# A change to a kernel

A Trainium2 kernel in raw Bass. Each change is traced through the code before it is run; then its result is given, and at the end why.

## The inputs

From the reference program:

~~~python
D_MODEL = 1024
BATCH = 1
SEQ = 2048
DEPTH = 1
DEC_BATCH = 8
DEC_SEQ = 4
PAST_LEN = 16384
PAGE_SIZE = 128
W_A = D_MODEL // 2
HGRN_EXPAND = 128
H_A = W_A // HGRN_EXPAND
DK = HGRN_EXPAND
DV = W_A // H_A
CHUNK = 32
W_B = D_MODEL // 2
POOL_WINDOWS = (2, 4, 8, 16)
N_POOL_GROUPS = len(POOL_WINDOWS)
G_B = W_B // N_POOL_GROUPS
POOL_BUF = max(POOL_WINDOWS) - 1
D_IN = 4 * W_A + 2 * W_B + 2 * D_MODEL
EPS = 1e-6
kernel_name = 'hgrn2_pool_gated_hybrid_step'
_drawn_inputs = setup_inputs
def setup_inputs(seed: int = 0) -> dict:
    key = jax.random.key(seed)
    ks = jax.random.split(key, 14)
    nrm = lambda k, s: jax.random.normal(k, s, jnp.float32)
    return {
        'x_prompt': nrm(ks[0], (BATCH, SEQ, D_MODEL)),
        'x_sample': nrm(ks[1], (DEC_BATCH, DEC_SEQ, D_MODEL)),
        'state_hgrn': 0.5 * nrm(ks[2], (DEPTH, DEC_BATCH, H_A, DK, DV)),
        'state_pool': nrm(ks[3], (DEPTH, DEC_BATCH, POOL_BUF, W_B)),
        'norm_g': 1.0 + 0.02 * nrm(ks[4], (DEPTH, D_MODEL)),
        'w_in': nrm(ks[5], (DEPTH, D_MODEL, D_IN)) * D_MODEL ** -0.5,
        'lb_logits': 0.1 * nrm(ks[6], (DEPTH + 1, W_A)),
        'hgrn_norm_g': 1.0 + 0.02 * nrm(ks[7], (DEPTH, DV)),
        'w_proj_a': nrm(ks[8], (DEPTH, W_A, D_MODEL)) * W_A ** -0.5,
        'w_pool': nrm(ks[9], (DEPTH, N_POOL_GROUPS, G_B, G_B)) * G_B ** -0.5,
        'pool_scale': 1.0 + 0.1 * nrm(ks[10], (DEPTH, W_B)),
        'w_proj_b': nrm(ks[11], (DEPTH, W_B, D_MODEL)) * W_B ** -0.5,
        'w_out': nrm(ks[12], (DEPTH, D_MODEL, D_MODEL)) * D_MODEL ** -0.5,
        'final_norm_g': 1.0 + 0.02 * nrm(ks[13], (D_MODEL,)),
    }
def setup_inputs(seed=0):
    import zlib
    import numpy as np
    out = dict(_drawn_inputs(seed))
    spreads = {}
    factors = {}
    for name, (base, spread) in spreads.items():
        noise = np.random.default_rng([zlib.crc32(name.encode()), seed]).standard_normal(out[name].shape)
        drawn = base * np.exp(spread * noise) if base else spread * noise
        out[name] = __import__('jax').numpy.asarray(drawn.astype(out[name].dtype))
    for name, factor in factors.items():
        out[name] = (out[name] * factor).astype(out[name].dtype)
    return out
~~~

## The kernel

This version passes the check below. Parts that the changes do not touch are left out, as marked.

~~~python
from contextlib import ExitStack
import numpy as np
import concourse.bass as bass
from concourse import mybir
F32 = mybir.dt.float32
F32R = mybir.dt.float32r
U32 = mybir.dt.uint32
ALU = mybir.AluOpType
ACT = mybir.ActivationFunctionType
P = 128
D = 1024
KD = D // P
SEQ = 2048
NB, NT = 8, 4
SAMPLE = NB * NT
T = 416
TILES = (SEQ + SAMPLE) // T
H = 4
G = 4
CHUNK = 32
NG = 3
PT = T - SAMPLE
BUF = 15
WINDOWS = (2, 4, 8, 16)
# ... lines 25 to 33 left out
UNITS += [(kind, g) for g in range(G) for kind in "ub"]
# ... lines 35 to 49 left out
MEANS_SPLIT = {19 + 2 * g: g for g in range(G)}
# ... lines 51 to 55 left out
for _s in range(NU):
    for _h in range(H):
        if _s == 4 * _h + 12:
# ... lines 59 to 65 stand in the diff
B5_USES.append(("yssq", 0))
C_NG, C_GN, C_PS, C_FG, C_LB = 0, 8, 9, 13, 21
# ... lines 68 to 75 left out
KJ = 4
DQ, DG, DR0, DR1, DK, C_FAC = 0, 4, 5, 8, 10, 14
TAIL = [slice(0, T // 2), slice(T // 2, T)]
RC_FIRST = G + 1
YNORM = 4
def step_kernel(nc, xT, w_all, consts, w_pool, s_in, buf_in, yT, sp_out, pp_out, ss_out, ps_out):
    with ExitStack() as ctx:
        start = (int(nc.sbuf_base) + 63) // 64 * 64
        top = [start]
        def put(name, shape, dt=F32, at=None, parts=P):
            size = 4 * int(np.prod(shape))
            if at is None:
                at = top[0]
                top[0] += (size + 31) // 32 * 32
            return nc.alloc_sbuf_tensor_at(name, [parts, *shape], dt, offset=at)
        def region(size):
            at = top[0]
            top[0] += (size + 31) // 32 * 32
            return at
        B = 4 * T
# ... lines 96 to 106 left out
        def pad(name, shape):
            assert 4 * int(np.prod(shape)) <= BS - B
            return put(name, shape, F32, pads.pop())
# ... lines 110 to 119 left out
        hg = [r1 + i * B for i in range(16)] + [r2 + i * B for i in range(8)] + [own, own + B]
        names = ["b", "d", "dl", "e1", "e2", "e4", "e30", "e31", "q20", "q21", "ga0", "ga1", "ga2", "os",
                 "osq", "rst", "og0", "og1", "sf0", "sf1", "qf0", "qf1", "kin0", "kin1", "vt", "logf"]
        buf = {n: put("h_" + n, [T], F32, at) for n, at in zip(names, hg)}
        sf = [buf["sf0"], buf["sf1"]]
        qf = [buf["qf0"], buf["qf1"]]
        kin = [buf["kin0"], buf["kin1"]]
        ga = [buf["ga0"], buf["ga1"], buf["ga2"]]
# ... lines 128 to 133 stand in the diff
        r3 = region(10 * B + 128)
        gA = [put(f"gA{i}", [T], F32, r3 + a * B) for i, a in enumerate((0, 2, 4))]
# ... lines 136 to 141 left out
        bg = [put("bg0", [T], F32, bg_own), put("bg1", [T], F32, r3 + 4 * B), put("bg2", [T], F32, r3 + 5 * B)]
# ... lines 143 to 155 left out
        sql = {n: put(f"sql_{n}", [T], F32R, at) for n, at in (("head", hg[names.index("osq")]), ("x", xacc_at),
# ... lines 157 to 160 left out
        s0 = [put(f"s0_{i}", [NB, P], F32, at) for i, at in enumerate((r3 + 4 * 4 * P, y_at + (KD + 5) * BS))]
        snew = [put(f"snew{i}", [NB, P], F32, at) for i, at in enumerate((r3 + 4 * B, xr_at + 4 * NB * P))]
        ktm_at = region(4 * 4 * P)
        ktm = put("ktm", [4, P], F32, ktm_at)
        ks = put("ks", [P], F32R, ktm_at + 3 * 4 * P)
        so_at = [r3 + 7 * B, xr_at + 2 * 4 * NB * P]
        so = [put(f"so{i}", [2, P], F32, at) for i, at in enumerate(so_at)]
        vs = [put(f"vs{i}", [P], F32R, at + 2 * 4 * P) for i, at in enumerate(so_at)]
# ... lines 169 to 174 left out
        qr0 = put("qr0", [NG, 3, CHUNK])
        qr1 = put("qr1", [NG, 2, CHUNK])
        kj4 = put("kj4", [NG, 4, CHUNK])
        q4 = [put(f"q4_{i}", [NG, 4, CHUNK]) for i in range(2)]
        wph, wplo = put("wph", [G, P], F32R, kj_at), put("wplo", [G, P], F32R, kj_at + 4 * G * P)
        assert kj_at + 8 * G * P <= top[0]
        pooled_hi = [put(f"pooled_hi{i}", [T], F32R, hg[names.index(n)]) for i, n in enumerate(("e1", "e2"))]
        pooled_lo = [put(f"pooled_lo{i}", [T], F32R, hg[names.index(n)]) for i, n in enumerate(("e4", "e30"))]
        fac = put("fac", [NG, C_FAC])
        fset = put("fset", [NG, C_FAC])
# ... lines 185 to 190 stand in the diff
        exts_size = 4 * G * NB * (BUF + NT)
        pas_size = 4 * NB * (BUF + NT)
        exts = put("exts", [G, NB, BUF + NT], F32, xsq_at)
        pas = put("pas", [NB, BUF + NT], F32, xsq_at + exts_size)
        pbs = put("pbs", [NB, BUF + NT], F32, xsq_at + exts_size + pas_size)
        assert exts_size + 2 * pas_size <= 3 * B
        wpl = put("wpl", [G, P])
        cst = pad("cst", [C_N])
        smask = put("smask", [T])
        smask_s = pad("smask_s", [SAMPLE])
        cmask = put("cmask", [NG, P])
        cmask_s = pad("cmask_s", [NB, NT])
        bmask = pad("bmask", [NB])
        sel = [pad(f"sel{r}", [NB, NT]) for r in range(2)]
        ones = put("ones", [P], F32, sqh_at)
        ones_r = put("ones_r", [P], F32R)
        ident = put("ident", [P])
        lb = pad("lb", [8, H])
        eps_t = pad("eps_t", [1])
        rc = put("rc", [G, BUF])
        ptmp = pad("ptmp", [BUF])
        assert top[0] <= nc.sbuf_usable_end, (top[0], nc.sbuf_usable_end)
# ... lines 213 to 218 stand in the diff
        w_landed = [sem(f"w_landed{i}") for i in range(RAW)]
        w0_landed = [sem(f"w0_landed{i}") for i in range(EARLY - RAW)]
        x0_landed = [sem(f"x0_landed{i}") for i in range(4)]
        xin_landed, xres_landed, cst_landed = sem("xin_landed"), sem("xres_landed"), sem("cst_landed")
        wpl_landed = sem("wpl_landed")
        s0_landed, buf_landed = [sem(f"s0_landed{i}") for i in range(2)], sem("buf_landed")
        y_stored, snew_stored, ends_stored = sem("y_stored"), sem("snew_stored"), sem("ends_stored")
        acc_done, tk_done, sc_done = sem("acc_done"), sem("tk_done"), sem("sc_done")
        p_done, o_done, ssq_done, mix_done = sem("p_done"), sem("o_done"), sem("ssq_done"), sem("mix_done")
        xssq_done, yssq_done = sem("xssq_done"), sem("yssq_done")
        whi_made, sq_made, sg_made, sb_made = sem("whi_made"), sem("sq_made"), sem("sg_made"), sem("sb_made")
        logf_made, exp_made, osq_made, rst_made = sem("logf_made"), sem("exp_made"), sem("osq_made"), sem("rst_made")
        xsq_made, xrs_made, hhi_made = sem("xsq_made"), sem("xrs_made"), sem("hhi_made")
        yhi_made, mhi_made, ysq_made, yrs_made = sem("yhi_made"), sem("mhi_made"), sem("ysq_made"), sem("yrs_made")
        lbe_made = sem("lbe_made")
        wlo_made, kin_made, b_made, d_made = sem("wlo_made"), sem("kin_made"), sem("b_made"), sem("d_made")
        q_made, s_made, s0_copied, og_made = sem("q_made"), sem("s_made"), sem("s0_copied"), sem("og_made")
        t1_made, ylo_made, rc_used, pooled_made = sem("t1_made"), sem("ylo_made"), sem("rc_used"), sem("pooled_made")
        hist_kept, ybm_made, mlo_made = sem("hist_kept"), sem("ybm_made"), sem("mlo_made")
        h32_made, hlo_made, y_made, vms_made = sem("h32_made"), sem("hlo_made"), sem("y_made"), sem("vms_made")
# ... lines 239 to 251 stand in the diff
        b4_read, b5_read = sem("b4_read"), sem("b5_read")
        def first(t):
            return t == 0
        def rows(g, j):
            r = 3 - j if g == 1 else j
            return slice(r * CHUNK, (r + 1) * CHUNK)
        def nth(t, per, i):
            return t * per + (i + 1)
# ... lines 260 to 267 left out
        def b4_done(t, use, h):
            return nth(t, len(B4_USES), B4_USES.index((use, h))) + 1
        def b5_done(t, use, h):
            return nth(t, len(B5_USES), B5_USES.index((use, h)))
        def raw(t, n):
            return wraw0[n - RAW] if first(t) and RAW <= n < EARLY else wraw[n % RAW]
        def raw_landed(engine, t, n):
            if first(t) and n < RAW:
                engine.wait_ge(w_landed[n], 16)
            elif first(t) and n < EARLY:
                engine.wait_ge(w0_landed[n - RAW], 16)
            else:
                engine.wait_ge(w_landed[n % RAW], 16 * (t * (NU // RAW) + n // RAW))
        def s_value(t, last, h, i):
# ... lines 282 to 287 stand in the diff
        def pooled_value(t, last, g):
            return t * G + g + 1
        block = ctx.enter_context(nc.Block())
        @block.sync
        def _(sp):
# ... lines 293 to 305 left out
            def tile(t, last):
                for s in range(NU):
                    for h in range(H):
# ... lines 309 to 315 stand in the diff
                        sp.dma_start(wraw[n % RAW][:], w_all[n % NU]).then_inc(w_landed[n % RAW], 16)
                    if s == 29 and not last:
# ... lines 318 to 321 left out
                    if s == 6 and last:
                        sp.wait_ge(ysplit, t)
                        sp.dma_start(s0[0][:], s_in[0]).then_inc(s0_landed[0], 16)
                        sp.wait_ge(acc_done, t * NA)
# ... lines 326 to 333 stand in the diff
                            sp.wait_ge(o_done, nth(t, H, h))
                            sp.dma_start(s0[h][:], s_in[h + 2]).then_inc(s0_landed[h], 16)
# ... lines 336 to 341 left out
                if last:
                    sp.dma_start(sp_out, carry[:]).then_inc(ends_stored, 16)
                    sp.wait_ge(ybm_made, nth(t, G, G - 1))
                    sp.dma_start(pp_out, ext[:, :, PT:PT + BUF]).then_inc(ends_stored, 16)
# ... lines 346 to 353 left out
            def values_out(t, h):
                n = t * H + h
                sp.wait_ge(z_sem("i", h), z_done(t, "i", h))
                sp.wait_ge(vtm_landed, n * 32)
                for a in range(4):
# ... lines 359 to 364 stand in the diff
                sp.wait_ge(o_done, n)
                if last:
                    sp.wait_ge(vms_made, 2 * h)
                sp.dma_start(vtm[:, 0:NG, :], v_mem[0:PT].rearrange("(g p) v -> p g v", p=P)).then_inc(vtm_landed, 16)
                sp.dma_start(vtm[0:SAMPLE, 3, :], v_mem[PT:T]).then_inc(vtm_landed, 16)
# ... lines 370 to 377 left out
        def _(pe):
            def three(out, parts, k_rhs, first, final):
                (wh, wl), (xh, xl) = parts, k_rhs
                pe.matmul(out, wh, xh, start=first, stop=False)
                pe.matmul(out, wh, xl, start=False, stop=False)
                return pe.matmul(out, wl, xh, start=False, stop=final)
            def small(t, last, s):
                for h in range(H):
                    base = 4 * h
                    if s == base + 12:
                        pe.wait_ge(ssplit, nth(t, H, h))
# ... lines 389 to 402 stand in the diff
                        for g in range(NG):
                            after = [qr0[:, g].rearrange("p j n -> p (j n)"), qr1[:, g].rearrange("p j n -> p (j n)"),
                                     q2[h % 2][:, g * P + 3 * CHUNK:(g + 1) * P]]
                            for j in range(3):
                                at = g * P + j * CHUNK
                                pe.matmul(B4[rows(g, j), at + CHUNK:(g + 1) * P], e4[:, at:at + CHUNK],
                                          after[j], start=True, stop=True)
                            for j in (3, 0, 1, 2):
                                c = slice(g * P + j * CHUNK, g * P + (j + 1) * CHUNK)
                                pe.matmul(B4[rows(g, j), c], e2[:, c], e1[:, c], start=True, stop=True)
                        pe.matmul(B4[0:SAMPLE, PT:T], e2[:, PT:T], e1[:, PT:T], start=True,
# ... lines 414 to 421 stand in the diff
                        elif last:
                            pe.wait_ge(s_made, s_value(t, last, h - 1, NG + NB - 1))
                        else:
                            pe.wait_ge(s_made, s_value(t, last, h - 1, 3))
                        if last:
                            pe.wait_ge(so_made, h + 1)
                        for g in range(NG):
                            mm = pe.matmul(B6[:, g * P:(g + 1) * P], ktm[:, g, :], vtm[:, g, :], start=True, stop=True)
                        if not last:
                            mm = pe.matmul(B6[:, 3 * P:4 * P], ktm[:, 3, :], vtm[:, 3, :], start=True, stop=True)
                        mm.then_inc(p_done, 1)
# ... lines 433 to 441 stand in the diff
                if s in MIX_SLOT:
# ... lines 443 to 455 stand in the diff
                    pe.wait_ge(xsplit, t + 1)
# ... lines 457 to 466 stand in the diff
            def sample_states(t, h):
                pe.wait_ge(s0_landed[h % 2], 16 * (h // 2 + 1))
                if not h:
                    pe.wait_ge(ybm_made, t * G)
                else:
                    pe.wait_ge(s_made, s_value(t, True, h - 1, NG + NB - 1))
                for b in range(NB):
                    r, j = divmod(b, 4)
                    mm = pe.matmul(B6[j * CHUNK:(j + 1) * CHUNK, r * P:(r + 1) * P], q2[h % 2][:, PT:T],
                                   s0[h % 2][:, b, :], start=True, stop=True)
                mm.then_inc(so_done, 1)
            def y_squares(t, last):
# ... lines 479 to 482 left out
                else:
                    pe.wait_ge(ybm_made, nth(t, G, G - 1))
                    for bank, c in zip((B5, B6), TAIL):
                        pe.matmul(bank[:, c], ones_r[:], sqh[:, c], start=True, stop=False)
                        pe.matmul(bank[:, c], ones_r[:], sql["y"][:, c], start=False, stop=False)
                    for i, (bank, c) in enumerate(zip((B5, B6), TAIL)):
                        pe.wait_ge(tail_squared, i + 1)
                        pe.matmul(bank[:, c], ones_r[:].bitcast(F32), ysq[(KD - 1) % 2][:, c], start=False,
# ... lines 491 to 494 left out
            def outputs(t, last, h):
# ... lines 496 to 504 left out
                pe.wait_ge(s_made, s_value(t, last, h, NG - 1))
# ... lines 506 to 514 left out
                if last:
                    pe.wait_ge(smasks, SMASKS)
# ... lines 517 to 614 left out
        def _(act):
            def split(t, n):
                raw_landed(act, t, n)
                act.activation(whi[n % RING][:], raw(t, n)[:], ACT.Copy).then_inc(whi_made, 1)
# ... lines 619 to 631 left out
            def h_hi(value, k):
                act.wait_ge(h32_made, (value - 2) * KD + k + 1)
                act.activation(hhi[k][:], h32[k % 2][:], ACT.Copy).then_inc(hhi_made, 1)
            def sigmoid(t, kind, i, out, done):
                if first(t):
                    act.wait_ge(scaled, SCALED.index((kind, i)) + 1)
                else:
                    act.wait_ge(acc_done, acc_ready(t, kind, i))
# ... lines 640 to 645 stand in the diff
                act.activation(e3[h % 2][:], bc[:], ACT.Exp).then_inc(exp_made, 1)
                act.wait_ge(d_made, nth(t, 2 * H, 2 * h))
# ... lines 648 to 650 left out
                act.activation(e4[:], dl[:], ACT.Exp).then_inc(exp_made, 1)
            def high_rows(out, src, second):
                act.activation(out[0:SAMPLE], src, ACT.Copy)
                return act.activation(out[second * SAMPLE:(second + 1) * SAMPLE], src, ACT.Copy)
# ... lines 655 to 659 left out
            def tile(t, last):
                for s in range(NU):
# ... lines 662 to 666 left out
                    for h in range(H):
                        if s == 4 * h + 1:
                            sigmoid(t, "f", h, sf[h % 2], z_sem("f", h))
                        if s == 4 * h + 2:
# ... lines 671 to 691 stand in the diff
                        if s == 4 * h + 13:
                            act.wait_ge(og_made, nth(t, H, h))
                            act.activation(yhi[h][:], og[h % 2][:], ACT.Copy).then_inc(yhi_made, 1)
# ... lines 695 to 702 left out
                    for g in range(G):
                        if s == 17 + 2 * g and not first(t):
                            act.wait_ge(acc_done, acc_ready(t, "u", g))
                            act.wait_ge(hist_kept, t * G)
                            z = z_bank("u", g)
                            if last:
                                act.activation(ext[:, g, BUF:BUF + PT], z[:, 0:PT], ACT.Copy)
                                act.activation(exts[:, g, :, BUF:BUF + NT],
                                               z[:, PT:T].rearrange("p (b n) -> p b n", n=NT),
                                               ACT.Copy).then_inc(z_sem("u", g), 1)
                            else:
                                act.activation(ext[:, g, BUF:EXT], z[:, 0:T], ACT.Copy).then_inc(z_sem("u", g), 1)
                        if s == 18 + 2 * g:
                            if g == 3:
                                act.wait_ge(ylo_made, nth(t, 8, Y_ORDER.index(4)))
                            sigmoid(t, "b", g, bg[g % 3], sb_made)
                    if s == 20:
# ... lines 720 to 722 left out
                        act.activation(wph[:], wpl[:], ACT.Copy).then_inc(wph_made, 1)
                    if s in MEANS_SPLIT:
# ... lines 725 to 728 left out
                        if g >= 2:
                            act.wait_ge(mix_done, nth(t, G, g - 2))
                        act.activation(pooled_hi[g % 2][:], pooled[g % 2][:], ACT.Copy).then_inc(pmh_made, 1)
                    if s in MIX_SLOT:
                        g = MIX_SLOT[s]
                        act.wait_ge(ybm_made, nth(t, G, g))
                        act.activation(yhi[4 + g][:], bg[g % 3][:], ACT.Copy).then_inc(yhi_made, 1)
# ... lines 736 to 746 left out
                    if kind == "y":
                        act.wait_ge(merged, nth(t, KD, j))
                        act.activation(mhi[j][:], mA[j % 2][:], ACT.Copy).then_inc(mhi_made, 1)
# ... lines 750 to 753 left out
                if last:
# ... lines 755 to 760 left out
                    for i, (bank, c) in enumerate(zip((B5, B6), TAIL)):
                        act.wait_ge(tail_summed, i + 1)
                        act.activation(yrs[:, c], bank[:, c], ACT.Ln, bias=eps_t[:], scale=1.0 / D).then_inc(tail_read, 1)
                    for i, c in enumerate(TAIL):
                        act.wait_ge(tail_read, i + 1)
                        ins = act.activation(yrs[:, c], yrs[:, c], ACT.Exp, scale=-0.5)
                    ins.then_inc(yrs_made, 1)
# ... lines 768 to 813 left out
        def _(dve):
# ... lines 815 to 818 left out
            def values(t, h):
# ... lines 820 to 825 left out
                dve.transpose(vt[:, PT:T], z[:, PT:T]).then_inc(z_sem("i", h), 1)
# ... lines 827 to 843 left out
            def sums(t, last, h):
                dve.wait_ge(logf_made, nth(t, H, h))
                parts = [(0, PT, CHUNK, smask[:, 0:PT]), (PT, T, NT, smask_s[:])] if last else [(0, T, CHUNK, smask[:])]
                for lo, hi, n, mask in parts:
                    ins = dve.tensor_tensor_scan(bc[:, lo:hi], mask, logf[:, lo:hi], 0.0, ALU.mult, ALU.add)
                ins.then_inc(b_made, 1)
                dve.wait_ge(b_made, nth(t, H, h))
                for out, at, sign in ((dd, 0, 1), (dl, 1, -1)):
                    for lo, hi, n, _ in parts:
                        v = bc[:, lo:hi].rearrange("p (c n) -> p c n", n=n)
                        m = n // 2 if at == 0 else n - 1
# ... lines 855 to 857 left out
                        ins = dve.tensor_tensor(o, a, b, ALU.subtract)
                    ins.then_inc(d_made, 1)
            def queries(t, h):
                dve.wait_ge(z_sem("q", h), z_done(t, "q", h))
                dve.wait_ge(exp_made, nth(t, 4 * H, 4 * h))
                dve.tensor_tensor(q2[h % 2][:], qf[h % 2][:], e3[h % 2][:], ALU.mult).then_inc(q_made, 1)
# ... lines 864 to 866 left out
                for at, src in ((DQ + 1, d), (DR0 + 1, d[:, :, 1:3]), (DR1 + 1, d[:, :, 2:3]), (DK + 1, d[:, :, 3:0:-1])):
                    dve.tensor_copy(fac[:, :, at:at + src.shape[2]], src).then_inc(dq_made, 1)
                dve.wait_ge(dq_made, nth(t, 5 * H, 5 * h + 3))
                dve.tensor_tensor_scan(dec[:].rearrange("p g j -> p (g j)"), fac[:].rearrange("p g j -> p (g j)"),
# ... lines 871 to 876 stand in the diff
                                  ALU.mult).then_inc(q_made, 1)
            def chunk_decay(h):
                return e3[h % 2][:, 0:PT].rearrange("p (g j n) -> p g j n", g=NG, n=CHUNK)[:, :, :, CHUNK - 1]
            def scores(t, last, h):
                dve.wait_ge(sc_done, nth(t, H, h))
                dve.wait_ge(o_done, t * H + h)
                if h == 0:
                    dve.wait_ge(s_made, t * H * 4)
                dve.tensor_copy(s_all[:, 0, :], carry[:, h, :]).then_inc(s0_copied, 1)
                dve.copy_predicated(at_sb[:, 0:PT], cmask[:].bitcast(U32).rearrange("p a b -> p (a b)"),
                                    B4[:, 0:PT])
                out3, mask3 = (ats[0:SAMPLE, :], cmask_s[0:SAMPLE]) if last else (
# ... lines 889 to 895 stand in the diff
                def decayed(out, src, factors):
                    dve.tensor_tensor(out, src, factors.unsqueeze(len(src.shape) - 1).broadcast_to(list(src.shape)),
                                      ALU.mult).then_inc(kj_made, 1)
                decayed(qr0[:], q[:, :, 1:4, :], dec[:, :, DR0:DR0 + 3])
                decayed(qr1[:], q[:, :, 2:4, :], dec[:, :, DR1:DR1 + 2])
# ... lines 901 to 914 stand in the diff
                return dve.tensor_tensor(out[place * SAMPLE:(place + 1) * SAMPLE], src, out[0:SAMPLE].bitcast(F32),
                                         ALU.subtract)
# ... lines 917 to 925 stand in the diff
                if b == 0:
                    dve.wait_ge(s0_landed[h % 2], 16 * (h // 2 + 1))
                    if h == 1:
                        dve.wait_ge(y_stored, 16 * (TILES - 1))
                    if h:
                        dve.wait_ge(snew_stored, 16 * h)
                e = PT + b * NT + NT - 1
                dve.scalar_tensor_tensor(out=snew[min(h, 1)][:, b, :], in0=s0[h % 2][:, b, :], scalar=e3[h % 2][:, e:e + 1],
                                         in1=(B7, B6)[b // 4][:, (b % 4) * P:(b % 4 + 1) * P], op0=ALU.mult,
                                         op1=ALU.add).then_inc(s_made, 1)
            def means(t, last, g):
                w = WINDOWS[g]
                src, srcs = (pb, pbs) if g % 2 else (pa, pas)
                n = PT if last else T
# ... lines 940 to 942 left out
                if g >= 2:
                    dve.wait_ge(mix_done, nth(t, G, g - 2))
                dve.tensor_tensor(ptmp[:], src[:, BUF:2 * BUF], rc[:, g, :], ALU.mult).then_inc(ptmp_made, 1)
                dve.scalar_tensor_tensor(out=pooled[g % 2][:, BUF:n], in0=src[:, 2 * BUF:BUF + n], scalar=1.0 / w,
                                         in1=ext[:, g, 2 * BUF:BUF + n], op0=ALU.mult, op1=ALU.subtract)
                if last:
                    dve.scalar_tensor_tensor(
                        out=pooled[g % 2][:, PT:T].rearrange("p (b n) -> p b n", n=NT), in0=srcs[:, :, BUF:BUF + NT],
                        scalar=1.0 / w, in1=exts[:, g, :, BUF:BUF + NT], op0=ALU.mult, op1=ALU.subtract)
                dve.wait_ge(ptmp_made, nth(t, G, g))
                dve.tensor_tensor(pooled[g % 2][:, 0:BUF], ptmp[:], ext[:, g, BUF:2 * BUF],
                                  ALU.subtract).then_inc(pooled_made, 1)
                if not last:
                    dve.wait_ge(pooled_made, nth(t, G, g))
# ... lines 957 to 972 left out
            def tile(t, last):
                for s in range(NU):
# ... lines 975 to 987 left out
                            dve.memset(v[:].bitcast(F32), 0.0)
                    if s == YNORM - 2 and not first(t):
# ... lines 990 to 997 stand in the diff
                        elif not first(t):
                            dve.wait_ge(yssq_done, t)
# ... lines 1000 to 1004 left out
                    for h in range(H):
# ... lines 1006 to 1008 left out
                                              ALU.mult, ALU.add).then_inc(kin_made, 1)
                        if s == 4 * h + 2:
# ... lines 1011 to 1032 stand in the diff
                                dve.wait_ge(split_v, 2 * h + 1)
                                low_rows(v, vtm[0:SAMPLE, 3, :], 1).then_inc(split_v, 1)
                                dve.wait_ge(split_v, 2 * h + 2)
                                dve.wait_ge(smasks, SMASKS)
                                n = 3 * SAMPLE
                                for half in range(2):
                                    dve.tensor_tensor(
# ... lines 1040 to 1050 stand in the diff
                                              ALU.subtract).then_inc(ylo_made, 1)
                    if s % 4 == 0 and 12 <= s <= 24:
# ... lines 1053 to 1058 left out
                    for g in range(G):
                        if s == 18 + 2 * g:
                            gated(t, "b", g, bg[g % 3], sb_made, cst[:, C_PS + g:C_PS + g + 1])
                        if s == 18 + 2 * g:
                            means(t, last, g)
                    if s == 21:
                        dve.wait_ge(wph_made, t + 1)
                        dve.tensor_tensor(wplo[:], wpl[:], wph[:].bitcast(F32), ALU.subtract).then_inc(wplo_made, 1)
                    if s in MEANS_SPLIT:
                        g = MEANS_SPLIT[s]
                        dve.wait_ge(pmh_made, nth(t, G, g))
                        dve.tensor_tensor(pooled_lo[g % 2][:], pooled[g % 2][:], pooled_hi[g % 2][:].bitcast(F32),
                                          ALU.subtract).then_inc(pml_made, 1)
                    if s in MIX_SLOT:
                        g = MIX_SLOT[s]
                        dve.wait_ge(mix_done, nth(t, G, g))
                        dve.wait_ge(z_sem("b", g), z_done(t, "b", g))
                        dve.tensor_tensor(bg[g % 3][:], (B6, B7)[g % 2][:, 0:T], bg[g % 3][:],
                                          ALU.mult).then_inc(ybm_made, 1)
                        dve.wait_ge(yhi_made, nth(t, 8, Y_ORDER.index(4 + g)))
                        dve.tensor_tensor(ylo[4 + g][:], bg[g % 3][:], yhi[4 + g][:].bitcast(F32),
                                          ALU.subtract).then_inc(ylo_made, 1)
                    if kind == "y":
# ... lines 1082 to 1088 left out
                    if s == 27 and not last:
                        for g in range(G):
                            ins = dve.memset(rc[:, g, :], 1.0 / WINDOWS[g])
                        ins.then_inc(rc_used, 1)
# ... lines 1093 to 1106 left out
            def split_squares(src, what, made, value):
                dve.tensor_copy(sqh[:], src[:]).then_inc(made[0], 1)
                dve.wait_ge(made[0], value)
                dve.tensor_tensor(sql[what][:], src[:], sqh[:].bitcast(F32), ALU.subtract).then_inc(made[1], 1)
# ... lines 1111 to 1157 left out
            def counts():
                for g in range(G):
                    dve.tensor_scalar(rc[:, g, :], rc[:, g, :], float(WINDOWS[g]), None, ALU.min).then_inc(rc_used, 1)
                dve.wait_ge(rc_used, G)
# ... lines 1162 to 1188 left out
        def _(pool):
            count = [0]
            def step(ins):
                ins.then_inc(masks, 1)
# ... lines 1193 to 1206 left out
            def windows(t, last, g):
# ... lines 1208 to 1212 left out
                for level in range(g + 1):
# ... lines 1214 to 1221 left out
                    else:
                        src = wins(level - 1)
# ... lines 1224 to 1233 left out
            def tile(t, last):
                for s in range(NU):
                    if s == 0 and not first(t):
                        y_sum(t - 1, KD - 1)
                    for h in range(H):
                        if s == 4 * h + 4:
                            pool.wait_ge(kin_made, nth(t, H, h))
                            pool.wait_ge(exp_made, nth(t, 4 * H, 4 * h + 2))
                            pool.tensor_tensor(e2[:], kin[h % 2][:], e2[:], ALU.mult).then_inc(k_made, 1)
                            pool.wait_ge(exp_made, nth(t, 4 * H, 4 * h + 3))
                            pool.tensor_tensor(e4[:], kin[h % 2][:], e4[:], ALU.mult).then_inc(k_made, 1)
# ... lines 1245 to 1281 left out
            def sample_step(ins):
                ins.then_inc(smasks, 1)
                count[0] += 1
                pool.wait_ge(smasks, count[0])
# ... lines 1286 to 1292 left out
            for r in range(2):
                sample_step(pool.memset(sel[r][:], 0.0))
                sample_step(pool.affine_select(out=sel[r][:], in_=sel[r][:], compare_op=ALU.not_equal, fill=1.0,
                                               base=r * P, pattern=[[-9 * NT, NB], [-1, NT]], channel_multiplier=1))
# ... lines 1297 to 1317 left out
    for kind, i in UNITS:
# ... lines 1319 to 1348 left out
~~~

## The check

Each version is built for the chip and then run in the instruction-level simulator with its race detector on. The run must end, and the outputs must be finite and agree with the reference within bounds. A version can fail by a data race, a semaphore race, a deadlock, NaN or inf, wrong values, a read of memory that it has not written, or a refusal by the build. The simulator fills memory that was never written with NaN and refuses most reads of bytes that still belong to an earlier tile.

## Change 1, to the kernel above

~~~diff
--- before.py
+++ after.py
@@ -59,7 +59,7 @@
             B4_USES.append(("ssq", _h))
         if _s == 4 * _h + 7:
             B4_USES.append(("scores", _h))
-        if _s == 4 * _h + 9:
+        if _s == 4 * _h + 10:
             B5_USES.append(("o", _h))
     if _s == XNORM:
         B4_USES.append(("xssq", 0))
@@ -128,6 +128,7 @@
         e3 = [buf["e30"], buf["e31"]]
         q2 = [buf["q20"], buf["q21"]]
         og = [buf["og0"], buf["og1"]]
+        kt = put("kt", [T], F32, hg[names.index("logf")])
         vt, logf, bc, dd, dl = buf["vt"], buf["logf"], buf["b"], buf["d"], buf["dl"]
         e1, e2, e4 = buf["e1"], buf["e2"], buf["e4"]
         o_sb, osq, rst = buf["os"], buf["osq"], buf["rst"]
@@ -185,6 +186,7 @@
         dec = put("dec", [NG, C_FAC])
         at_sb = put("at_sb", [T])
         ats = pad("ats", [SAMPLE])
+        dg = [pad(f"dg{i}", [NG]) for i in range(2)]
         carry = put("carry", [H, P])
         EXT = BUF + T
         ext = put("ext", [G, EXT])
@@ -213,6 +215,7 @@
         lb0, oml, noml = lb[:, 0], lb[:, 1], lb[:, 2]
         Z = [ctx.enter_context(nc.psum_tensor(f"Z{i}", [P, 512], F32)) for i in range(NZ)]
         B4, B5, B6, B7 = [ctx.enter_context(nc.psum_tensor(f"B{i}", [P, 512], F32)) for i in range(4, 8)]
+        k_mem = nc.dram_tensor("k_blocks", (T, P), F32, kind="Internal").ap()
         v_mem = nc.dram_tensor("v_blocks", (T, P), F32, kind="Internal").ap()
         def sem(name):
             return ctx.enter_context(nc.semaphore(name))
@@ -239,13 +242,15 @@
         lb_made, zeroed, ptmp_made = sem("lb_made"), sem("zeroed"), sem("ptmp_made")
         wph_made, wplo_made, pmh_made, pml_made = sem("wph_made"), sem("wplo_made"), sem("pmh_made"), sem("pml_made")
         x0_summed, scaled, tail_read = sem("x0_summed"), sem("scaled"), sem("tail_read")
-        kj_made, dq_made, ktm_made = sem("kj_made"), sem("dq_made"), sem("ktm_made")
+        kj_made, dq_made = sem("kj_made"), sem("dq_made")
+        kt_made, k_kept, ktm_landed, dg_made = sem("kt_made"), sem("k_kept"), sem("ktm_landed"), sem("dg_made")
         v_scaled, v_kept, vtm_landed = sem("v_scaled"), sem("v_kept"), sem("vtm_landed")
         ssplit, xsplit, ysplit = sem("ssplit"), sem("xsplit"), sem("ysplit")
         ssplit_hi, xsplit_hi, ysplit_hi = sem("ssplit_hi"), sem("xsplit_hi"), sem("ysplit_hi")
         k_made, win_made, merged = sem("k_made"), sem("win_made"), sem("merged")
         xacc_made, yacc_made, masks = sem("xacc_made"), sem("yacc_made"), sem("masks")
-        smasks, so_done, so_made, split_k, split_v = (sem("smasks"), sem("so_done"), sem("so_made"), sem("split_k"),
+        smasks, so_done, so_made, kh_made, split_k, split_v = (sem("smasks"), sem("so_done"), sem("so_made"), sem("kh_made"),
+                                                               sem("split_k"),
                                                       sem("split_v"))
         tail_made, tail_squared, tail_summed = sem("tail_made"), sem("tail_squared"), sem("tail_summed")
         z_read = [sem(f"z_read{i}") for i in range(NZ)]
@@ -282,6 +287,8 @@
             return t * 4 * H + h * (NG + NB if last else 4) + i + 1
         def p_value(t, last, h, i):
             return t * H + h * (3 if last else 1) + i + 1
+        def k_value(t, last, h):
+            return 32 * t * H + (16 if last else 32) * (h + 1)
         def win_value(t, last, g, level, sample=False):
             before = sum(range(1, g + 1)) * (2 if last else 1)
             return t * 10 + before + (2 * level + sample if last else level) + 1
@@ -309,7 +316,11 @@
                         if s == 4 * h + 7:
                             values_out(t, h)
                         if s == 4 * h + 9:
+                            keys_out(t, last, h)
+                        if s == 4 * h + 10:
                             values_in(t, last, h)
+                        if s == 4 * h + 11:
+                            keys_in(t, last, h)
                     n = s + RAW
                     if (n < NU or not last) and not (first(t) and n < FIRST):
                         sp.wait_ge(wlo_made, nth(t, NU, s))
@@ -326,8 +337,8 @@
                         sp.dma_start(s0[1][:], s_in[1]).then_inc(s0_landed[1], 16)
                         sp.wait_ge(h32_made, (TILES - 1) * KD)
                         sp.dma_start(exts[:, :, :, 0:BUF], buf_in).then_inc(buf_landed, 16)
-                    if last and s in (13, 17, 21, 25):
-                        h = (s - 13) // 4
+                    if last and s in (14, 18, 22, 26):
+                        h = (s - 14) // 4
                         sp.wait_ge(s_made, s_value(t, last, h, NG + NB - 1))
                         sp.dma_start(ss_out[h], snew[min(h, 1)][:]).then_inc(snew_stored, 16)
                         if h < 2:
@@ -359,6 +370,23 @@
                     sp.dma_start(v_mem[:, a * CHUNK:(a + 1) * CHUNK].rearrange("(c i) j -> i c j", i=CHUNK),
                                  vt[a * CHUNK:(a + 1) * CHUNK, :].rearrange("p (c j) -> p c j", j=CHUNK)
                                  ).then_inc(v_kept, 16)
+            def keys_out(t, last, h):
+                n = t * H + h
+                rows_out = PT if last else T
+                sp.wait_ge(kt_made, n + 1)
+                if n:
+                    sp.wait_ge(ktm_landed, k_value(t, last, h - 1) if h else 32 * n)
+                for a in range(4):
+                    sp.dma_start(k_mem[0:rows_out, a * CHUNK:(a + 1) * CHUNK].rearrange("(c i) j -> i c j", i=CHUNK),
+                                 kt[a * CHUNK:(a + 1) * CHUNK, 0:rows_out].rearrange("p (c j) -> p c j", j=CHUNK)
+                                 ).then_inc(k_kept, 16)
+            def keys_in(t, last, h):
+                n = t * H + h
+                sp.wait_ge(k_kept, n * 64 + 64)
+                sp.wait_ge(p_done, t * H + h * (3 if last else 1))
+                sp.dma_start(ktm[:, 0:NG, :], k_mem[0:PT].rearrange("(g p) v -> p g v", p=P)).then_inc(ktm_landed, 16)
+                if not last:
+                    sp.dma_start(ktm[0:SAMPLE, 3, :], k_mem[PT:T]).then_inc(ktm_landed, 16)
             def values_in(t, last, h):
                 n = t * H + h
                 sp.wait_ge(v_kept, n * 64 + 64)
@@ -389,14 +417,14 @@
                         pe.wait_ge(b4_read, b4_done(t, "ssq", h) - 1)
                         sum_squares(B4, "head").then_inc(ssq_done, 1)
                     if s == base + 7:
-                        pe.wait_ge(kj_made, nth(t, KJ * H, KJ * h + KJ - 1))
-                        if not h:
-                            pe.wait_ge(ybm_made, t * G)
-                        elif last:
-                            pe.wait_ge(s_made, s_value(t, last, h - 1, NG + 3))
-                        else:
-                            pe.wait_ge(ktm_made, nth(t, H, h - 1))
-                        transposes(B7, kj4[:].rearrange("p g j n -> p (g j n)"), tk_done, e4)
+                        pe.wait_ge(kj_made, nth(t, KJ * H, KJ * h + 1))
+                        if last:
+                            pe.wait_ge(k_made, nth(t, 2 * H, 2 * h + 1))
+                            if h:
+                                pe.wait_ge(s_made, s_value(t, last, h - 1, NG + 3))
+                            else:
+                                pe.wait_ge(ybm_made, t * G)
+                            pe.transpose(B7[0:SAMPLE, 3 * P:4 * P], e4[:, PT:T], ident[:]).then_inc(tk_done, 1)
                         pe.wait_ge(q_made, nth(t, 3 * H, 3 * h + 1))
                         pe.wait_ge(k_made, nth(t, 2 * H, 2 * h + 1))
                         pe.wait_ge(b4_read, b4_done(t, "scores", h) - 1)
@@ -414,8 +442,8 @@
                                   stop=True).then_inc(sc_done, 1)
                         if last:
                             sample_states(t, h)
-                    if s == base + 8:
-                        pe.wait_ge(ktm_made, nth(t, H, h))
+                    if s == base + 9:
+                        pe.wait_ge(ktm_landed, k_value(t, last, h))
                         pe.wait_ge(vtm_landed, 32 * nth(t, H, h))
                         if not h:
                             pe.wait_ge(ybm_made, t * G)
@@ -433,9 +461,9 @@
                         if last:
                             pe.wait_ge(vms_made, 2 * h + 1)
                             sample_products(h, B7, vms[0])
-                    if s == base + 9:
+                    if s == base + 10:
                         outputs(t, last, h)
-                    if s == base + 9 and last:
+                    if s == base + 10 and last:
                         pe.wait_ge(s_made, s_value(t, last, h, NG - 1))
                         pe.wait_ge(vms_made, 2 * h + 2)
                         sample_products(h, B6, vms[1])
@@ -443,13 +471,15 @@
                     g = MIX_SLOT[s]
                     pe.wait_ge(wplo_made, t + 1)
                     pe.wait_ge(pml_made, nth(t, G, g))
-                    if g == 1:
-                        pe.wait_ge(ktm_made, nth(t, H, H - 1))
-                    if g < 2:
+                    if g == 0 and last:
+                        pe.wait_ge(s_made, s_value(t, last, H - 1, NG + 3))
+                    elif g == 0:
+                        pe.wait_ge(ybm_made, t * G)
+                    elif g == 1:
                         pe.wait_ge(s_made, s_value(t, last, H - 1, NG + NB - 1 if last else 3))
                     else:
                         pe.wait_ge(ybm_made, nth(t, G, g - 2))
-                    three((B6, B7)[g % 2][:, 0:T], (wph[:, g, :], wplo[:, g, :]),
+                    three((B7, B6)[g % 2][:, 0:T], (wph[:, g, :], wplo[:, g, :]),
                           (pooled_hi[g % 2][:], pooled_lo[g % 2][:]), True, True).then_inc(mix_done, 1)
                 if s == XNORM and not last:
                     pe.wait_ge(b4_read, b4_done(t, "xssq", 0) - 1)
@@ -457,10 +487,6 @@
                     sum_squares(B4, "x").then_inc(xssq_done, 1)
                 if s == YNORM and not first(t):
                     y_squares(t - 1, False)
-            def transposes(bank, src, done, rest):
-                for g in range(NG):
-                    pe.transpose(bank[:, g * P:(g + 1) * P], src[:, g * P:(g + 1) * P], ident[:])
-                pe.transpose(bank[0:SAMPLE, 3 * P:4 * P], rest[:, PT:T], ident[:]).then_inc(done, 1)
             def sample_products(h, bank, v):
                 pe.wait_ge(split_k, h + 1)
                 pe.matmul(bank[:], ks[0:3 * SAMPLE], v[0:3 * SAMPLE], start=True, stop=True).then_inc(p_done, 1)
@@ -640,6 +666,7 @@
                 act.activation(out[:], z_bank(kind, i)[:, 0:T], ACT.Sigmoid).then_inc(done, 1)
             def decays(t, last, h):
                 act.wait_ge(z_sem("f", h), z_done(t, "f", h))
+                act.wait_ge(k_kept, 64 * (t * H + h))
                 act.activation(logf[:], sf[h % 2][:], ACT.Ln, bias=lb0[:, h:h + 1],
                                scale=oml[:, h:h + 1]).then_inc(logf_made, 1)
                 act.wait_ge(b_made, nth(t, H, h))
@@ -671,21 +698,16 @@
                             sigmoid(t, "q", h, qf[h % 2], sq_made)
                         if s == 4 * h + 4:
                             sigmoid(t, "g", h, ga[h % 3], sg_made)
-                        if s == 4 * h + 7:
-                            act.wait_ge(tk_done, nth(t, H, h))
-                            rest = B7[0:SAMPLE, 3 * P:4 * P]
-                            act.activation(ktm[:, 0:3, :], B7[:, 0:3 * P].rearrange("p (g v) -> p g v", v=P), ACT.Copy)
-                            if last:
-                                high_rows(ks, rest, 1).then_inc(ktm_made, 1)
-                            else:
-                                act.activation(ktm[0:SAMPLE, 3, :], rest, ACT.Copy).then_inc(ktm_made, 1)
                         if s == 4 * h + 7 and last:
+                            act.wait_ge(tk_done, h + 1)
+                            high_rows(ks, B7[0:SAMPLE, 3 * P:4 * P], 1).then_inc(kh_made, 1)
                             act.wait_ge(so_done, h + 1)
                             act.activation(so[h // 2][:], B6[:, 0:2 * P].rearrange("p (r v) -> p r v", v=P),
                                            ACT.Copy).then_inc(so_made, 1)
+                        if s == 4 * h + 8 and last:
                             act.wait_ge(vtm_landed, 32 * nth(t, H, h))
                             high_rows(vs[h // 2], vtm[0:SAMPLE, 3, :], 2).then_inc(split_v, 1)
-                        if s == 4 * h + 9:
+                        if s == 4 * h + 10:
                             act.wait_ge(o_done, nth(t, H, h))
                             act.activation(osq[:], B5[:, 0:T], ACT.Square).then_inc(osq_made, 1)
                             act.activation(o_sb[:], B5[:, 0:T], ACT.Copy).then_inc(b5_read, 1)
@@ -871,6 +893,7 @@
                                        fset[:].rearrange("p g j -> p (g j)"), 0.0, ALU.mult,
                                        ALU.add).then_inc(dq_made, 1)
                 dve.wait_ge(dq_made, nth(t, 5 * H, 5 * h + 4))
+                dve.tensor_copy(dg[h % 2][:], dec[:, :, DG]).then_inc(dg_made, 1)
                 dve.wait_ge(q_made, nth(t, 3 * H, 3 * h))
                 dve.tensor_tensor(q4[h % 2][:], q2[h % 2][:, 0:PT].rearrange("p (g j n) -> p g j n", g=NG, n=CHUNK),
                                   dec[:, :, DQ:DQ + 4].unsqueeze(3).broadcast_to([P, NG, 4, CHUNK]),
@@ -889,7 +912,7 @@
                     at_sb[0:SAMPLE, PT:T], cmask[0:SAMPLE, 0:1, 0:SAMPLE])
                 dve.copy_predicated(out3, mask3.bitcast(U32).rearrange("p a b -> p (a b)"),
                                     B4[0:SAMPLE, PT:T]).then_inc(b4_read, 1)
-            def decayed_keys(t, h):
+            def decayed_keys(t, last, h):
                 dve.wait_ge(k_made, nth(t, 2 * H, 2 * h + 1))
                 k2 = e4[:, 0:PT].rearrange("p (g j n) -> p g j n", g=NG, n=CHUNK)
                 q = q2[h % 2][:, 0:PT].rearrange("p (g j n) -> p g j n", g=NG, n=CHUNK)
@@ -901,14 +924,21 @@
                 end = dec[:, :, DK + 3:DK - 1:-1]
                 decayed(kj4[:, 0:NG:2], k2[:, 0:NG:2], end[:, 0:NG:2])
                 decayed(kj4[:, 1, ::-1], k2[:, 1], end[:, 1])
+                dve.wait_ge(k_kept, 64 * (t * H + h))
+                dve.wait_ge(kj_made, nth(t, KJ * H, KJ * h + KJ - 1))
+                ins = dve.transpose(kt[:, 0:PT], kj4[:].rearrange("p g j n -> p (g j n)"))
+                if not last:
+                    ins = dve.transpose(kt[:, PT:T], e4[:, PT:T])
+                ins.then_inc(kt_made, 1)
             def update(t, last, h, g):
                 if g == 0:
+                    dve.wait_ge(dg_made, nth(t, H, h))
                     dve.wait_ge(p_done, p_value(t, last, h, 0))
                 else:
                     dve.wait_ge(s_made, s_value(t, last, h, g - 1))
                 s_in = s_all[:, g, :] if g else carry[:, h, :]
                 s_out = carry[:, h, :] if g == (NG - 1 if last else NG) else s_all[:, g + 1, :]
-                decay = dec[:, g, DG:DG + 1] if g < NG else e3[h % 2][:, T - 1:T]
+                decay = dg[h % 2][:, g:g + 1] if g < NG else e3[h % 2][:, T - 1:T]
                 dve.scalar_tensor_tensor(out=s_out, in0=s_in, scalar=decay, in1=B6[:, g * P:(g + 1) * P],
                                          op0=ALU.mult, op1=ALU.add).then_inc(s_made, 1)
             def low_rows(out, src, place):
@@ -917,9 +947,9 @@
             def updates(t, last, h):
                 for g in range(NG if last else NG + 1):
                     update(t, last, h, g)
-                if last:
-                    for b in range(4):
-                        sample_update(t, h, b)
+            def sample_updates(t, h, at):
+                for b in range(at, at + 4):
+                    sample_update(t, h, b)
             def sample_update(t, h, b):
                 if b % 4 == 0:
                     dve.wait_ge(p_done, p_value(t, True, h, 1 + b // 4))
@@ -990,8 +1020,8 @@
                         y_split(t - 1, False)
                     if 5 <= s <= 8 and not first(t):
                         output(t - 1, range(2 * s - 10, 2 * s - 8))
-                    if s % 4 == 2 and 10 <= s <= 22:
-                        h = (s - 10) // 4
+                    if s % 4 == 3 and 11 <= s <= 23:
+                        h = (s - 11) // 4
                         dve.wait_ge(osq_made, nth(t, H, h))
                         if h:
                             dve.wait_ge(ssq_done, nth(t, H, h - 1))
@@ -1011,22 +1041,24 @@
                             gated(t, "q", h, qf[h % 2], sq_made, QSCALE)
                         if s == 4 * h + 4:
                             gated(t, "g", h, ga[h % 3], sg_made, cst[:, C_GN:C_GN + 1])
-                            if h and not last:
-                                updates(t, last, h - 1)
                             sums(t, last, h)
-                            if h and last:
-                                updates(t, last, h - 1)
                             queries(t, h)
+                        if s == 4 * h + 9:
+                            updates(t, last, h)
+                            if last and h == H - 1:
+                                sample_updates(t, h, 0)
                         if s == 4 * h + 5:
-                            decayed_keys(t, h)
+                            decayed_keys(t, last, h)
+                            if last and h:
+                                sample_updates(t, h - 1, 0)
                         if s == 4 * h + 7:
                             scores(t, last, h)
                             if last:
-                                dve.wait_ge(ktm_made, nth(t, H, h))
+                                dve.wait_ge(kh_made, h + 1)
                                 low_rows(ks, B7[0:SAMPLE, 3 * P:4 * P], 2).then_inc(split_k, 1)
                         if s == 4 * h + 3 and not first(t):
                             values(t, h)
-                        if s == 4 * h + 7:
+                        if s == 4 * h + 8:
                             if last:
                                 dve.wait_ge(vtm_landed, 32 * nth(t, H, h))
                                 v = vs[h // 2]
@@ -1040,11 +1072,8 @@
                                         vms[half][0:n], v[0:n].bitcast(F32).unsqueeze(1).broadcast_to([n, 4, P]),
                                         bmask[0:n, 4 * half:4 * half + 4].unsqueeze(2).broadcast_to([n, 4, P]),
                                         ALU.mult).then_inc(vms_made, 1)
-                        if s == 4 * h + 8 and h == H - 1:
-                            updates(t, last, h)
-                        if s == 4 * h + 9 and last:
-                            for b in range(4, NB):
-                                sample_update(t, h, b)
+                        if s == 4 * h + 10 and last:
+                            sample_updates(t, h, 4)
                         if s == 4 * h + 13:
                             dve.wait_ge(yhi_made, nth(t, 8, Y_ORDER.index(h)))
                             dve.tensor_tensor(ylo[h][:], og[h % 2][:], yhi[h][:].bitcast(F32),
~~~

### Trace

1. Hunks, in order.
   - B5 use `("o", h)` moves from slot 4h+9 to 4h+10.
   - `kt` is added on the bytes of `logf`, `dg[0..1]` takes two pads, and `k_mem` is added in DRAM.
   - `ktm_made` goes. `kt_made`, `k_kept`, `ktm_landed`, `dg_made` and `kh_made` arrive, with `k_value`.
   - SP: `keys_out` at 4h+9, `values_in` at 4h+10, `keys_in` at 4h+11, state stores one slot later.
   - PE: the B7 key transposes go, except the last tile's 32 rows. Products move to 4h+9 and outputs to 4h+10. The mix banks become `(B7, B6)[g % 2]` with new waits.
   - ACT: `decays` waits `k_kept`; the copies into `ktm` go.
   - DVE: `dg` copy, `kt` transposes, updates at 4h+9, sample updates split, squares at 4h+11.

2. Layout of the new key path. A VectorE transpose works on 32×32 blocks, as the Trainium skill's VectorE page states, so kt[32a+i, 32c+j] = src[32a+j, 32c+i]. `keys_out` writes k_mem[32c+i, 32a+j] from kt[32a+i, 32c+j], so row = time and column = feature. `keys_in` gives ktm[p, g, v] = k_mem[128g+p, v], which is the removed PE transpose's layout. PT = 384 and T = 416 are multiples of 32. The values hold.

3. Do the DMA counts cover the data? Four stores add 64 to `k_kept`, and `keys_in` waits `n * 64 + 64`. An ordinary tile adds 32 per head to `ktm_landed`. The last tile (t=4) adds 16, so head 0 reaches 512+16, head 3 512+64, as `k_value` says. `keys_out` for t=4, h=0 waits 32·16 = 512; for h=2 it waits 512+32. Every wait is for the full total of what has been issued, so no partial increments can satisfy it early.

4. `kt` over `logf`. `sums(h)` waits `b_made` after its scan, so `logf` is consumed at slot 4h+4, before the transpose at 4h+5. The next `logf` write waits `k_kept` at 64·(tH+h), when all earlier stores have landed. Both directions are closed.

5. `ktm` reuse: `keys_in` waits `p_done` at `t * H + h * (3 if last else 1)`, which covers the previous head's readers. In the last tile `ks` occupies plane 3, and there `keys_in` skips that plane. `ks` for head h is rewritten after `tk_done`, whose transpose at slot 4h+7 follows the products of 4h+6 on PE; matmuls complete in program order, per the skill's TensorE page.

6. Decay factors: `queries(h+1)` at slot 4h+8 rewrites `dec` before `updates(h)` at 4h+9. `dg[h % 2]` is copied at 4h+4 and overwritten only at 4h+12, and `update` waits `dg_made`. Whether `pads` has two more entries is on left-out lines.

7. Can the rings block? DVE at 4h+9 needs PE's products at 4h+9, which need SP's `keys_in` at 4h+11. SP passes weight waits for units up to 4h+10 on the way. The old last tile had DVE at 4h+7 needing SP at 4h+9, the same distance of two slots. The exact lead of `wlo_made` is left out; no cycle is shown.

8. Removed waits: `kj4` is now read only by DVE itself. `qr0` and `qr1` are rewritten at 4h+9, after `scores(h)` waited `sc_done` at 4h+7. `e4` is rewritten by ACT after `d_made` of head h+1, which follows that same wait. PE waits for the two query products through `KJ * h + 1`, meaning a count of 4h+2 within the tile. Nothing opens here.

9. State order: `updates(h)` at 4h+9, then `sample_updates(h, 0)`, then `sample_updates(h, 4)` at 4h+10, so `s_made` counts in index order. Outputs at 4h+10 read `s_all`, and `scores(h+1)` waits `o_done` before reuse. `osq` for head h+1 follows PE's sum of squares for head h at 4h+12. These hold.

10. Mix banks. PE now writes `three((B7, B6)[g % 2][:, 0:T], ...)`: g=0 to B7, g=1 to B6, g=2 to B7, g=3 to B6. The reader in DVE's `MIX_SLOT` block is outside every hunk and remains `(B6, B7)[g % 2][:, 0:T]`. So g=0 reads B6, which holds head 3's state products. g=1 reads B7, where g=0 or perhaps already g=2 was written. The gate is multiplied by the wrong group's data in every tile, which reaches `bg`, `yhi` and `ylo`.

11. Is the crossed read at least ordered with the next write? PE's g=1 writes B6 and waits `wplo_made`, `pml_made` for g=1, and `s_made` for head 3. DVE reads B6 for g=0 after `mix_done` of g=0. The old code made g=0 wait for head 3's last sample update, whose products were on PE at slot 21, so `MIX_SLOT[0]` cannot be before 21. `pml_made` for g=1 is raised at DVE slot 21, in a block ahead of the mix block. In an ordinary tile `s_made` for head 3 is also raised at slot 21, in the head loop, ahead of it too. All three waits of g=1 can therefore be met before DVE's g=0 read of B6.

12. Next pair: g=2 writes B7 and waits `ybm_made` for g=0, but B7's reader is now g=1. g=3 writes B6 and waits for g=1, but its reader is g=2. The waits protect the bank one group too early. Any ordering through weight splits sits on left-out lines. The skill's PSUM page says a TensorE write and a VectorE read on one bank × quadrant collide and that the hardware does not arbitrate.

13. Weighing. The wrong bank is certain and would end in wrong values if the run completed. The mix waits, however, leave PE's next write unordered with DVE's crossed read, already in the first tile, and a race detector meets that before outputs are compared. The forecast is a data race on B6 or B7 between the mix matmuls and the `ybm_made` multiply, with wrong values as the alternative if unseen weight waits happen to order the pair.

Verdict before the run: it fails with a data race (chance of passing: 2 in 100).

### Result

The version failed with a data race.

~~~text
PsumBankConflict: PSUM bank conflict (core 0): DVE READ(B6) and the earlier PE WRITE(B6) both use PSUM bank 6, partitions 0-31, and nothing orders them: the earlier instruction is PE instruction #706 and engine DVE is only synchronized with PE instructions through #679.
Prior Instruction I-2088 :  PE Matmult out=[dt.float32@B6_set:[[512, 128], [1, 416]]] in=[dt.float32r@pooled_hi1_199_set:[[416, 128], [1, 416]], dt.float32r@wplo_197_set+128:[[512, 128], [1, 128]]] start_tensor_calc=False stop_tensor_calc=True tile_size=(128, 128) tile_position=(0, 0)  update:S[mix_done]++1
Current Instruction I-12577 : DVE TensorTensor wait:S[z_read1]>=5 out=[dt.float32@bg0_154_set:[[416, 128], [1, 416]]] in=[dt.float32@B6_set:[[512, 128], [1, 416]], dt.float32@bg0_154_set:[[416, 128], [1, 416]]] op=AluOpType.mult  update:S[ybm_made]++1
~~~

## Trying a fix

Steps 10 and 11 of the trace found this. PE #706, with `pooled_hi1` and `wplo+128`, is the g=1 matmul into B6; I-12577, on `bg0`, is DVE's g=0 multiply, which still picks B6. DVE has seen PE only through #679. The reader must use the swapped tuple.

~~~diff
--- before.py
+++ after.py
@@ -1103,5 +1103,5 @@
                         dve.wait_ge(mix_done, nth(t, G, g))
                         dve.wait_ge(z_sem("b", g), z_done(t, "b", g))
-                        dve.tensor_tensor(bg[g % 3][:], (B6, B7)[g % 2][:, 0:T], bg[g % 3][:],
+                        dve.tensor_tensor(bg[g % 3][:], (B7, B6)[g % 2][:, 0:T], bg[g % 3][:],
                                           ALU.mult).then_inc(ybm_made, 1)
                         dve.wait_ge(yhi_made, nth(t, 8, Y_ORDER.index(4 + g)))
~~~

DVE now reads g=0 from B7 and g=1 from B6, each after its own `mix_done`. PE's g=2 and g=3 wait `ybm_made` of g-2, which is then the reader of the same bank. Head 3's state waits cover B6 for g=1 and, in the last tile, B7 for g=0. No count or space changes. The risk is a second fault in later tiles, above all the last tile's reordered sample work, which the first run never reached. Chance of passing: 81 in 100.

The patched version passed the check.

The run confirms that the check met no second fault in any tile, the last tile's reordered sample work included; the patched version was not run on a chip. The patch cures the fault: it corrects the bank read, adds no wait and gives up nothing of the change. Turning PE's tuple back to `(B6, B7)` is the other place, but in the last tile the wait of g=0 would then have to cover head 3's last sample update, which reads B6.

## Why change 1 failed

Waits set by group, as PE's wait for `ybm_made` of g-2 is here, protect a PSUM bank only if the group's writer and reader name the same bank. Before the change both sides used `(B6, B7)[g % 2]`, so `mix_done` put each read after its own write, and PE's waits on `ybm_made` put it before the next write of that bank.

A chip would be harmed as well, by the collision that step 12 describes. Without overlap in time, g=0 would still read a bank that does not hold its own product.

The trace in hindsight. The forecast was right. Step 10 decided it: the matmul banks are swapped while the reader "remains `(B6, B7)[g % 2][:, 0:T]`". Step 11 named the very pair reported. The result settles the doubt in step 13 about "unseen weight waits": nothing orders that pair.

The count in step 8, "4h+2 within the tile", is right: the wait is `nth(t, KJ * H, KJ * h + 1)`, and `nth` adds one to 4h+1. Steps 6 and 7 leaned on left-out lines and said so; the patched version passed, so the check found nothing against them. Step 12 speaks of the crossed banks, which the patch removes, and the first run stopped at the pair of step 11, so neither run tested it.

To carry over. When a change swaps the PSUM banks of a producer, find each reader that picks its bank by its own index expression and check that it was swapped too; otherwise the semaphores order the wrong pairs.
